# A change to a kernel

A Trainium2 kernel in Tile for eight cores. Each change is traced through the code before it is run; then its result is given, and at the end why.

## The inputs

From the reference program:

~~~python
D_MODEL = 1024
BATCH = 1
SEQ = 1024
DEPTH = 1
HEAD_DIM = 64
HEADS_PER_GROUP = 8
DILATED_GROUPS = ((128, 1), (512, 4), (2048, 16))
N_ATTN_HEADS = HEADS_PER_GROUP * len(DILATED_GROUPS)
ATTN_QKV_WIDTH = N_ATTN_HEADS * HEAD_DIM
ATTN_OUT_WIDTH = HEADS_PER_GROUP * HEAD_DIM
N_FOURIER_GROUPS = 4
FOURIER_GROUP_DIM = 128
FOURIER_WIDTH = N_FOURIER_GROUPS * FOURIER_GROUP_DIM
D_FF = 4 * D_MODEL
NUM_BUCKETS = 32
REL_MAX_DISTANCE = 1024
Q_OFF = 0
K_OFF = Q_OFF + ATTN_QKV_WIDTH
V_OFF = K_OFF + ATTN_QKV_WIDTH
F_OFF = V_OFF + ATTN_QKV_WIDTH
GA_OFF = F_OFF + FOURIER_WIDTH
GF_OFF = GA_OFF + D_MODEL
IN_WIDTH = GF_OFF + D_MODEL
DEEPNORM_ALPHA = (2 * DEPTH) ** 0.25
DEEPNORM_BETA = (8 * DEPTH) ** -0.25
LN_EPS = 1e-5
NEG_INF = -1e30
kernel_name = "hybrid_fourier_dilated_attn_encoder"
_drawn_inputs = setup_float32
def setup_float32(seed: int = 0) -> dict:
    key = jax.random.key(0)
    ks = jax.random.split(key, 16)
    f32 = jnp.float32
    nrm = lambda k, shape, scale: jax.random.normal(k, shape, f32) * scale
    return {
        "x": nrm(ks[0], (BATCH, SEQ, D_MODEL), 1.0),
        "rel_bias": nrm(ks[1], (NUM_BUCKETS, N_ATTN_HEADS), 0.1),
        "w_in": nrm(ks[2], (DEPTH, D_MODEL, IN_WIDTH), D_MODEL ** -0.5),
        "w_fourier_out": nrm(ks[3], (DEPTH, FOURIER_WIDTH, D_MODEL), DEEPNORM_BETA * FOURIER_WIDTH ** -0.5),
        "w_attn_out": nrm(ks[4], (DEPTH, ATTN_OUT_WIDTH, D_MODEL), DEEPNORM_BETA * ATTN_OUT_WIDTH ** -0.5),
        "w_out": nrm(ks[5], (DEPTH, D_MODEL, D_MODEL), DEEPNORM_BETA * D_MODEL ** -0.5),
        "ln1_g": 1.0 + nrm(ks[6], (DEPTH, D_MODEL), 0.02),
        "ln1_b": nrm(ks[7], (DEPTH, D_MODEL), 0.02),
        "w_up": nrm(ks[8], (DEPTH, D_MODEL, D_FF), D_MODEL ** -0.5),
        "b_up": nrm(ks[9], (DEPTH, D_FF), 0.02),
        "w_down": nrm(ks[10], (DEPTH, D_FF, D_MODEL), DEEPNORM_BETA * D_FF ** -0.5),
        "b_down": nrm(ks[11], (DEPTH, D_MODEL), 0.02),
        "ln2_g": 1.0 + nrm(ks[12], (DEPTH, D_MODEL), 0.02),
        "ln2_b": nrm(ks[13], (DEPTH, D_MODEL), 0.02),
    }
def setup_float32(seed=0):
    import zlib
    import numpy as np
    out = dict(_drawn_inputs(seed))
    spreads = {}
    factors = {'rel_bias': 8.0,
     'w_attn_out': 3.436,
     'ln1_b': 2.766,
     'b_up': 4.658,
     'b_down': 3.946,
     'ln2_g': 2.889,
     'ln2_b': 2.747}
    for name, (base, spread) in spreads.items():
        noise = np.random.default_rng([zlib.crc32(name.encode()), seed]).standard_normal(out[name].shape)
        drawn = base * np.exp(spread * noise) if base else spread * noise
        out[name] = __import__('jax').numpy.asarray(drawn.astype(out[name].dtype))
    for name, factor in factors.items():
        out[name] = (out[name] * factor).astype(out[name].dtype)
    return out
def setup_inputs():
    return {k: jnp.asarray(v).astype(jnp.bfloat16) for k, v in setup_float32(0).items()}
~~~

## The kernel

This version passes the check below. Parts that the changes do not touch are left out, as marked.

~~~python
import math
import numpy as np
import ml_dtypes
import concourse.bass as bass
from concourse import mybir
from concourse.masks import make_identity
BF = mybir.dt.bfloat16
F32 = mybir.dt.float32
ACT = mybir.ActivationFunctionType
OP = mybir.AluOpType
GROUPS = [list(range(8))]
ALPHA = 2.0 ** 0.25
EPS = 1e-5
NEG = -1e30
W = 384
CORES = ("core_a", "core_b", "hbm")
def input_shard_spec():
    return {
        "w_fourier_out": (None, None, CORES),
        "w_attn_out": (None, None, CORES),
        "w_up": (None, None, CORES),
        "b_up": (None, CORES),
        "w_down": (None, CORES, None),
    }
# ... lines 25 to 30 left out
def _bias_onehot():
    oh = np.zeros((33, 6, W), np.float32)
    for g, d in enumerate((1, 4, 16)):
        for rev in range(2):
            i = np.arange(W)
            rel = (192 - i) if rev else (i - 192)
            if g < 2:
                b, ok = _buckets(rel * d), np.abs(rel) <= 64
            else:
                b, ok = _buckets(rel // 2 * d), (rel % 2 == 0) & (np.abs(rel) <= 126)
            oh[b[ok], 2 * g + rev, i[ok]] = 1.0
            oh[32, 2 * g + rev, i[~ok]] = NEG
    return oh.reshape(33, 6 * W).astype(ml_dtypes.bfloat16)
def _chan_dft():
    ch = np.arange(64)[:, None]
    t = np.zeros((8, 64, 128), np.float64)
    for c in range(8):
        j = 2 * np.arange(64)[None, :] + c % 2
        a = 2 * np.pi * ((ch * j) % 128) / 128
        t[c, :, 0:64] = np.cos(a) / math.sqrt(128)
        t[c, :, 64:128] = np.sin(a) / math.sqrt(128)
    return t.reshape(8 * 64, 128).astype(ml_dtypes.bfloat16)
def _fold_sign():
    s = np.ones((8, 128), np.float32)
    s[1::2] = -1.0
    return s.reshape(1024, 1)
def _seq_dft():
    s = np.arange(512)
    a = 2 * np.pi * ((s[:, None] * s[None, :]) % 1024) / 1024
    t = np.stack([np.cos(a) / 32, np.sin(a) / 32], 0)
    return t.reshape(1024, 512).astype(ml_dtypes.bfloat16)
def _f32_consts():
    signs = ((1, 1, 1, 1), (1, -1, 1, -1), (1, 1, -1, -1), (1, -1, -1, 1))
    c = np.zeros((4, 128, 128), np.float32)
    for j, sg in enumerate(signs):
        for b in range(4):
            for b2 in range(4):
                for t in range(32):
                    c[j, 32 * b + t, 32 * b2 + t] = sg[b] / 4
    return np.ascontiguousarray(c.transpose(1, 0, 2)).reshape(128, 512)
def _red_onehot():
    c = np.zeros((128, 2, 32), np.float32)
    for s in range(2):
        for p in range(128):
            c[p, s, 16 * s + p % 16] = 1.0
    return c.reshape(128, 64).astype(ml_dtypes.bfloat16)
def _alt():
    r = np.where(np.arange(512) % 2 == 0, 1.0, -1.0) / 32
    return r.reshape(1, 512).astype(ml_dtypes.bfloat16)
def _weave(a, b):
    n, m = len(a), len(b)
    j = 0
    for i, f in enumerate(a):
        f()
        while j < m and (j + 1) * n <= (i + 1) * m:
            b[j]()
            j += 1
    for f in b[j:]:
        f()
def kernel(tc, ins, outs):
    with tc.manual_schedule(engines={mybir.EngineType.PE, mybir.EngineType.Activation, mybir.EngineType.DVE, mybir.EngineType.Pool}):
        _kernel(tc, ins, outs)
def _kernel(tc, ins, outs):
    nc = tc.nc
    out = outs[0]
    pid = nc.sync.partition_id()
    pida = nc.scalar.partition_id()
    oh_d = nc.inline_tensor(_bias_onehot(), name="oh_d")
    cd_d = nc.inline_tensor(_chan_dft(), name="cd_d")
    sd_d = nc.inline_tensor(_seq_dft(), name="sd_d")
    fc_d = nc.inline_tensor(_f32_consts(), name="fc_d")
    ro_d = nc.inline_tensor(_red_onehot(), name="ro_d")
    al_d = nc.inline_tensor(_alt(), name="al_d")
    sg_d = nc.inline_tensor(_fold_sign(), name="sg_d")
    with (
        tc.sbuf_pool(name="sb", bufs=1) as sb,
        tc.sbuf_pool(name="wk", bufs=2) as wk,
        tc.psum_pool(name="ps", bufs=1) as ps,
        tc.tile_pool(name="dr", bufs=1, space=bass.MemoryType.DRAM) as dr,
        nc.allow_non_contiguous_dma(reason="small strided loads"),
        nc.allow_low_precision(reason="bf16 max"),
    ):
        def mm_tile(dt=F32, n=512):
            return ps.tile([128, n], dt, name="mm", tag="mm", bufs=3)
        def s_tile():
            return ps.tile([128, 512], F32, name="s", tag="s", bufs=3)
        def acc_tile():
            return ps.tile([128, 512], F32, name="acc", tag="acc", bufs=1)
        def sm_tile(shape, dt=F32):
            return ps.tile(shape, dt, name="sm", tag="sm", bufs=1)
        wz = sb.tile([128, 512], BF, name="wz")
        nc.vector.memset(wz[:], 0.0)
        def warm(n, w):
            pw = s_tile()
            for i in range(n):
                nc.tensor.matmul(pw[:, 0:w], wz[:, 0:128], wz[:, 0:w], start=True, stop=True, skip_group_check=True)
        warm(24, 128)
        w_in = ins["w_in"][0].rearrange("(k p) c -> p k c", p=128)
        tab = sb.tile([33, 3], BF, name="tab")
        nc.vector.memset(tab[32:33], 1.0)
        nc.sync.dma_start(
            out=tab[0:32],
            in_=ins["rel_bias"].rearrange("b (g h) -> b g h", h=8)[:, :, bass.ds(pid, 1)].rearrange("b g o -> b (g o)"),
        )
        xk = sb.tile([128, 8, 128], BF, name="xk")
        nc.sync.dma_start(out=xk[:], in_=ins["x"][0].rearrange("(t p) d -> p t d", p=128)[:, :, bass.ds(pid * 128, 128)])
        oh = sb.tile([33, 6 * W], BF, name="oh", tag="early2")
        nc.scalar.dma_start(out=oh[:], in_=oh_d[:, :])
        wq = sb.tile([128, 8, 3, 128], BF, name="wq", tag="wqh", bufs=2)
        wv = sb.tile([128, 8, 3, 64], BF, name="wv", tag="wqh", bufs=2)
        def head_cols(sec, g, i):
            o = 1536 * sec + 512 * g
            return w_in[:, :, o:o + 512][:, :, bass.ds(i * 64, 64)]
        for g in range(3):
            for c in range(2):
                nc.sync.dma_start(out=wq[:, :, g, 64 * c:64 * c + 64], in_=head_cols(c, g, pid))
        gb = sb.tile([128, 5, 256], BF, name="gb")
        for i, nm in enumerate(("ln1_g", "ln1_b", "b_down", "ln2_g", "ln2_b")):
            for c in range(4):
                nc.sync.dma_start(out=gb[32 * c:32 * c + 32, i, :], in_=ins[nm][0:1, 256 * c:256 * c + 256].to_broadcast([32, 256]))
        al = sb.tile([1, 512], BF, name="al")
        nc.sync.dma_start(out=al[:], in_=al_d[:, :])
        alc = sb.tile([128, 1], BF, name="alc")
        nc.sync.dma_start(out=alc[:], in_=al_d[0:1, 0:128].rearrange("o p -> p o"))
        bu16 = sb.tile([128, 4], BF, name="bu16")
        nc.sync.dma_start(out=bu16[:], in_=ins["b_up"][0].rearrange("(m p) -> p m", p=128))
        fc = sb.tile([128, 512], F32, name="fc")
        nc.sync.dma_start(out=fc[:], in_=fc_d[:, :])
        ro = sb.tile([128, 2, 32], BF, name="ro")
        nc.sync.dma_start(out=ro[:].rearrange("p s t -> p (s t)"), in_=ro_d[:, :])
        ident = sb.tile([128, 128], BF, name="ident")
        make_identity(nc, ident[:])
        xm = sb.tile([128, 1024], BF, name="xm")
        xT = sb.tile([128, 8, 1024], BF, name="xT", tag="xt")
        big = sb.tile([128, 8, 1024], BF, name="bigr", tag="big")
        mTs = [sb.tile([128, 8, 64], BF, name=f"mTall{h}") for h in range(2)]
        hTs = [sb.tile([128, 8, 512], BF, name=f"hT{h}") for h in range(2)]
        cm = tc.collective(replica_groups=GROUPS, shared_outs=[xT[:], big[:], mTs[0][:], mTs[1][:], hTs[0][:]], sems=9)
        cc = cm.__enter__()
        def send(i, dst, src, cc=cc, **kw):
            inc = cc.remote_dma_broadcast_einops(dst, src, remote_sem=cc.sems[i], **kw)
            cc.wait_inc(cc.sems[i], inc, acquire=[dst])
        ag = dict(repeat="R p f -> S p R f")
        tabr = sb.tile([33, 3, 128], BF, name="tabr")
        nc.vector.tensor_copy(tabr[:], tab[:].unsqueeze(2).to_broadcast([33, 3, 128]))
        px = mm_tile(BF, 1024)
        for t in range(8):
            nc.tensor.transpose(px[:, t * 128:(t + 1) * 128], xk[:, t, :], ident[:])
        nc.vector.tensor_copy(xm[:, 0:256], px[:, 0:256])
        nc.scalar.copy(xm[:, 256:512], px[:, 256:512])
        nc.vector.tensor_copy(xm[:, 512:1024], px[:, 512:1024])
        for i, (a, b) in enumerate(((0, 256), (256, 512), (512, 1024))):
            send(i, xT[:, :, a:b], xm[:, a:b], **ag)
        V = sb.tile([128, 3, 8, 128], BF, name="V")
        nc.gpsimd.memset(V[:, :, :, 64:128], 1.0)
        Q = sb.tile([65, 3, 1024], BF, name="Q")
        K = sb.tile([65, 3, 1024], BF, name="K")
        nc.gpsimd.memset(K[64:65], 1.0)
        mhalf = sb.tile([128, 2], F32, name="mhalf")
        nc.gpsimd.memset(mhalf[:], -0.5)
        svs = [sb.tile([128, 2, 8], F32, name=f"sv{i}") for i in range(6)]
        for sv in svs:
            nc.gpsimd.memset(sv[:], math.sqrt(EPS))
        wf = sb.tile([128, 8, 128], BF, name="wf")
        sg = sb.tile([128, 1], F32, name="sg")
        cd = sb.tile([64, 128], BF, name="cd")
        wg = sb.tile([128, 8, 2, 128], BF, name="wg")
        sd = sb.tile([128, 2, 4, 512], BF, name="sd", tag="sdd")
        wy = sb.tile([128, 8, 128], BF, name="wy")
        wo = sb.tile([128, 8, 1024], BF, name="wo")
        xr = sb.tile([128, 2, 2, 256], BF, name="xr")
        wu = sb.tile([128, 8, 512], BF, name="wu")
        wd = sb.tile([128, 4, 1024], BF, name="wd")
        def load_v():
            for g in range(3):
                nc.scalar.dma_start(out=wv[:, :, g, :], in_=head_cols(2, g, pida))
        def load_f():
            nc.scalar.dma_start(out=wf[:], in_=w_in[:, :, 4608:5120][:, :, bass.ds((pida // 2) * 128, 128)])
            nc.scalar.dma_start(out=sg[:], in_=sg_d[bass.ds(pida * 128, 128), :])
            nc.scalar.dma_start(out=cd[:], in_=cd_d[bass.ds(pida * 64, 64), :])
        def load_sd():
            for f in range(2):
                nc.scalar.dma_start(out=sd[:, f], in_=sd_d[512 * f:512 * f + 512, :].rearrange("(t p) s -> p t s", p=128))
        def load_g():
            for i in range(2):
                nc.scalar.dma_start(out=wg[:, :, i, :], in_=w_in[:, :, 5120 + 1024 * i:6144 + 1024 * i][:, :, bass.ds(pida * 128, 128)])
        def load_y():
            nc.scalar.dma_start(out=wy[0:64], in_=ins["w_attn_out"][0].rearrange("(r e) c -> e r c", e=64))
            for i in range(2):
                nc.scalar.dma_start(
                    out=wy[64:128, i:8:2, :], in_=ins["w_fourier_out"][0].rearrange("(g m p) c -> m p g c", g=4, p=2)[:, i])
        def load_x():
            for h in range(2):
                for c in range(4):
                    nc.scalar.dma_start(
                        out=xr[32 * c:32 * c + 32, h],
                        in_=ins["x"][0, 512 * h:512 * h + 512, 256 * c:256 * c + 256][bass.ds(pida * 64, 64), :].rearrange("(q t) f -> t q f", q=2))
        def load_o():
            for i in range(4):
                nc.scalar.dma_start(out=wo[:, 2 * i:2 * i + 2], in_=ins["w_out"][0, 256 * i:256 * i + 256].rearrange("(k p) c -> p k c", p=128))
        def load_mlp():
            for i in range(2):
                nc.scalar.dma_start(out=wu[:, 4 * i:4 * i + 4], in_=ins["w_up"][0, 512 * i:512 * i + 512].rearrange("(k p) c -> p k c", p=128))
            for i in range(2):
                nc.scalar.dma_start(out=wd[:, 2 * i:2 * i + 2], in_=ins["w_down"][0, 256 * i:256 * i + 256].rearrange("(k p) c -> p k c", p=128))
        vsb = sb.tile([128, 6, W], BF, name="vsb", tag="early")
        for i in range(6):
            p = mm_tile()
            nc.tensor.matmul(p[:, 0:W], tabr[:, i // 2, :], oh[:, i * W:(i + 1) * W], start=True, stop=True)
            if i % 2:
                nc.scalar.activation(vsb[:, i, :], p[:, 0:W], ACT.Copy, scale=8.0)
            else:
                nc.vector.tensor_scalar(vsb[:, i, :], p[:, 0:W], 8.0, None, OP.mult)
        vdr = dr.tile([6, 128 * W], BF, name="vdr")
        nc.scalar.dma_start(out=vdr[:].rearrange("v (p w) -> p v w", p=128), in_=vsb[:])
        toe = vdr[:, 128:128 + 128 * (W - 1)].rearrange("v (p w) -> p v w", w=W - 1)
        BT = sb.tile([128, 6, 256], BF, name="BT")
        nc.gpsimd.dma_start(out=BT[:], in_=toe[:, :, 0:256])
        warm(2, 512)
        def evac_qk(n, g, p):
            nc.scalar.copy(Q[0:64, g, n * 512:(n + 1) * 512], p[0:64, :])
            nc.vector.tensor_copy(K[0:64, g, n * 512:(n + 1) * 512], p[64:128, :])
        def proj_qk(n, g):
            p = mm_tile()
            def mm(k):
                nc.tensor.matmul(p[:], wq[:, k, g, :], xT[:, k, n * 512:(n + 1) * 512], start=k == 0, stop=k == 7)
                if k == 7:
                    evac_qk(n, g, p)
            return [lambda k=k: mm(k) for k in range(8)]
        def toks(t, g, i):
            if g == 0:
                return t[:, 128 * i:128 * i + 128]
            if g == 1:
                s = 512 * (i // 4) + i % 4
                return t[:, s:s + 509:4]
            return t[:, i:i + 1017:8]
        mall = sb.tile([128, 24], F32, name="mall")
        def first_pass(g, i, dst):
            if g == 0:
                lo, hi = max(0, 128 * i - 64), min(1024, 128 * i + 192)
                kk, b0 = K[0:64, 0, lo:hi], lo - (128 * i - 64)
                bias = BT[:, 0, b0:b0 + hi - lo]
                n = hi - lo
            elif g == 1:
                h, r = divmod(i, 4)
                kk = K[0:64, 1, r + 4 * 64 * h:r + 4 * (64 * h + 191) + 1:4]
                bias = BT[:, 2, 64 - 64 * h:256 - 64 * h]
                n = 192
            else:
                kk = toks(K[0:64, 2, :], 2, i)
                bias = BT[:, 4, 64:192]
                n = 128
            nc.tensor.matmul(dst[:, 0:n], toks(Q[0:64, g, :], g, i), kk, start=True, stop=True, skip_group_check=True)
            c = g * 8 + i
            def reduce():
                junk = wk.tile([128, 256], BF, name="junk", tag="junk")
                nc.vector.tensor_tensor_reduce(junk[:, 0:n], dst[:, 0:n], bias, 1.0, NEG, OP.add, OP.max, mall[:, c:c + 1])
            return reduce
        def first_pass_pairs(g):
            def pair(i):
                st = s_tile()
                r0 = first_pass(g, i, st[:, 0:256])
                r1 = first_pass(g, i + 1, st[:, 256:512])
                r0()
                r1()
            return [lambda i=i: pair(i) for i in range(0, 8, 2)]
        def proj_v(g):
            p = mm_tile()
            def mm(i, k):
                nc.tensor.matmul(p[:, 64 * i:64 * i + 64], toks(xT[:, k, :], g, i), wv[:, k, g, :], start=k == 0, stop=k == 7, skip_group_check=True)
                if i == 7 and k == 7:
                    nc.scalar.copy(V[:, g, :, 0:64], p[:].rearrange("p (i c) -> p i c", i=8))
            return [lambda i=i, k=k: mm(i, k) for i in range(8) for k in range(8)]
        def run(*lists):
            for l in lists:
                for f in l:
                    f()
        pq = [mm_tile() for g in range(3)]
        for i in range(2):
            for g in range(3):
                for k in range(8):
                    nc.tensor.matmul(pq[g][:, 256 * i:256 * i + 256], wq[:, k, g, :], xT[:, k, 256 * i:256 * i + 256], start=k == 0, stop=k == 7, skip_group_check=True)
                if i:
                    evac_qk(0, g, pq[g])
                    (load_v, load_f, load_sd)[g]()
        fp0, fp1, fp2 = (first_pass_pairs(g) for g in range(3))
        run(proj_qk(1, 0))
        load_y()
        _weave(proj_qk(1, 1), fp0[0:1])
        _weave(proj_qk(1, 2), fp0[1:2])
        load_g()
        v0, v1, v2 = proj_v(0), proj_v(1), proj_v(2)
        _weave(v0 + v1, fp0[2:] + fp1 + fp2)
        w64 = sb.tile([128, 8, 64], BF, name="w64")
        u_sb = sb.tile([64, 1024], BF, name="u_sb")
        load_x()
        load_o()
        def gate(h, i):
            p = mm_tile()
            for k in range(8):
                nc.tensor.matmul(p[:], wg[:, k, i, :], xT[:, k, 512 * h:512 * h + 512], start=k == 0, stop=k == 7)
            tg = sb.tile([128, 512], BF, name=f"tg{h}{i}")
            nc.scalar.activation(tg[:], p[:], ACT.Tanh, scale=0.5)
            return tg
        mneg = sb.tile([128, 24], BF, name="mneg")
        nc.vector.tensor_scalar(mneg[:], mall[:], -1.0, None, OP.mult)
        pm = sm_tile([24, 128], BF)
        nc.tensor.transpose(pm[:], mneg[:], ident[:])
        mT = sb.tile([24, 128], BF, name="mT")
        nc.vector.tensor_copy(mT[:], pm[:])
        nc.vector.scalar_tensor_tensor(w64[:], wf[:, :, 64:128], sg[:, 0:1], wf[:, :, 0:64], OP.mult, OP.add)
        mrow = sb.tile([65, 24, 128], BF, name="mrow", tag="early")
        nc.sync.dma_start(out=mrow[64:65], in_=mT[:])
        run(v2)
        pu = mm_tile()
        for k in range(8):
            for n in range(2):
                nc.tensor.matmul(pu[64 * n:64 * n + 64, :], w64[:, k, :], xT[:, k, n * 512:(n + 1) * 512], start=k == 0, stop=k == 7, skip_group_check=True)
        mr0 = mrow[64:65, 0:8, :].rearrange("o a b -> o (a b)")
        mr1 = mrow[64:65, 8:16, :].rearrange("o (h r) p -> o h p r", h=2)
        mr2 = mrow[64:65, 16:24, :].rearrange("o r n -> o n r")
        mt = sb.tile([65, 1024], BF, name="mt", tag="early2")
        def union_max(h):
            sl = slice(512 * h, 512 * h + 512)
            nc.vector.tensor_tensor(
                mt[64:65, sl].rearrange("o (p r) -> o p r", r=4), mr0[:, sl].rearrange("o (p r) -> o p r", r=4), mr1[:, h], OP.min)
            nc.vector.tensor_tensor(
                Q[64:65, 0, sl].rearrange("o (n r) -> o n r", r=8), mt[64:65, sl].rearrange("o (n r) -> o n r", r=8), mr2[:, 64 * h:64 * h + 64, :], OP.min)
            nc.scalar.copy(Q[64:65, 1, sl], Q[64:65, 0, sl])
            nc.vector.tensor_copy(Q[64:65, 2, sl], Q[64:65, 0, sl])
# ... lines 361 to 364 left out
        ue = sb.tile([64, 512], BF, name="ue")
        uo = sb.tile([64, 512], BF, name="uo")
        nc.gpsimd.memset(uo[:, 0:1], 0.0)
        nc.gpsimd.tensor_copy(ue[:, 0:1], u_sb[:, 0:1])
        nc.vector.tensor_tensor(ue[:, 1:512], u_sb[:, 1:512], u_sb[:, 1023:512:-1], OP.add)
        nc.vector.tensor_tensor(uo[:, 1:512], u_sb[:, 1:512], u_sb[:, 1023:512:-1], OP.subtract)
        load_mlp()
        aF = sb.tile([128, 1024], BF, name="aF")
        zc = sb.tile([128, 4, 64], BF, name="zc")
        zs = sb.tile([128, 4, 64], BF, name="zs")
        zn = sb.tile([128, 4, 64], BF, name="zn")
        z1 = sb.tile([1, 64], BF, name="z1")
# ... lines 377 to 404 left out
        def regions(h):
            r = []
            for j in range(8):
                lo, hi = max(512 * h, 128 * j - 64), min(512 * h + 512, 128 * j + 192)
                if lo < hi:
                    b0 = lo - (128 * j - 64)
                    r.append((0, j, hi - lo, BT[:, 1, b0:b0 + hi - lo], (lo, 1)))
            for rr in range(4):
                for kt in range(2):
                    lo, hi = max(128 * h, 128 * kt - 64), min(128 * h + 128, 128 * kt + 192)
                    b0 = lo - (128 * kt - 64)
                    r.append((1, kt * 4 + rr, hi - lo, BT[:, 3, b0:b0 + hi - lo], (rr + 4 * lo, 4)))
            for i in range(8):
                r.append((2, i, 64, BT[:, 5, 64 + 64 * h:128 + 64 * h], (512 * h + i, 8)))
            return r
        def view(t, start, step, n):
            return t[:, start:start + step * (n - 1) + 1:step] if step > 1 else t[:, start:start + n]
        def pack(regs):
            banks, cur, used = [], [], 0
            for r in regs:
                if used + r[2] > 512 or (cur and cur[0][0][0] != r[0]):
                    banks.append((cur, used))
                    cur, used = [], 0
                cur.append((r, used))
                used += r[2]
            banks.append((cur, used))
            return banks
        def second_pass(h):
            nc.scalar.preload_act_table_set("natural_log_exp_and_others")
            acc = acc_tile()
            banks = pack(regions(h))
            pts = []
            def scores(bi):
                regs, used = banks[bi]
                st = s_tile()
                for (g, kt, n, bias, (s0, sp)), o in regs:
                    nc.tensor.matmul(st[:, o:o + n], ident[:], bias, start=True, stop=False, skip_group_check=True)
                    nc.tensor.matmul(st[:, o:o + n], toks(K[0:65, g, :], g, kt), view(Q[0:65, g, :], s0, sp, n), start=False, stop=True, skip_group_check=True)
                pt = wk.tile([128, 512], BF, name="pt", tag="pt", bufs=3)
                nc.scalar.activation(pt[:, 0:used], st[:, 0:used], ACT.Exp, scale=0.125)
                pts.append(pt)
            def values(bi):
                regs, used = banks[bi]
                for ri, ((g, kt, n, bias, (s0, sp)), o) in enumerate(regs):
                    nc.tensor.matmul(
                        view(acc[:], s0 - 512 * h, sp, n), V[:, g, kt, :], pts[bi][:, o:o + n],
                        start=bi == 0 and ri == 0, stop=bi == len(banks) - 1 and ri == len(regs) - 1, skip_group_check=True)
            nb = len(banks)
            def step(b):
                if b < nb:
                    scores(b)
                if b >= 2:
                    values(b - 2)
            def divide():
                rec = wk.tile([64, 512], F32, name="rec", tag="rec", bufs=1)
                nc.scalar.activation(rec[:], acc[64:128, :], ACT.Ln)
                nc.scalar.activation(rec[:], rec[:], ACT.Exp, scale=-1.0)
                nc.vector.tensor_tensor(aF[0:64, 512 * h:512 * h + 512], acc[0:64, :], rec[:], OP.mult)
            return [lambda b=b: step(b) for b in range(nb + 2)], divide
        def merge(h):
            ya, yf = mm_tile(), mm_tile()
            c = slice(512 * h, 512 * h + 512)
            for r in range(8):
                nc.tensor.matmul(ya[:], wy[0:64, r, :], big[0:64, r, c], start=r == 0, stop=r == 7)
                nc.tensor.matmul(yf[:], wy[64:128, r, :], big[64:128, r, c], start=r == 0, stop=r == 7)
            m1 = wk.tile([128, 512], BF, name="m1", tag="m1", bufs=1)
            m2 = wk.tile([128, 512], BF, name="m2", tag="m2", bufs=1)
            mg = sb.tile([128, 512], BF, name=f"mg{h}")
            nc.vector.scalar_tensor_tensor(m1[:], tgs[h, 0][:], 1.0, ya[:], OP.add, OP.mult)
            nc.vector.scalar_tensor_tensor(m2[:], tgs[h, 1][:], 1.0, yf[:], OP.add, OP.mult)
            nc.vector.tensor_tensor(mg[:], m1[:], m2[:], OP.add)
            return mg
        def ln_a(r, nq):
            st6 = wk.tile([128, 2, 6], F32, name="st6", tag="st6")
            mv = wk.tile([128, 2, 2], F32, name="mv", tag="mv")
            for q in range(nq):
                nc.vector.bn_stats(st6[:, q, :], r[:, q, :])
            for q in range(nq):
                nc.vector.bn_aggr(mv[:, q, :], st6[:, q, :])
            return mv
        def ln_b(mv, nq):
            pst = sm_tile([128, 2, 8])
            nc.tensor.matmul(pst[:, 0:nq, 0:2], fc[:, 0:128], mv[:, 0:nq, :], start=True, stop=True, skip_group_check=True)
            for j in range(3):
                nc.tensor.matmul(pst[:, 0:nq, 2 + j], fc[:, 128 * (j + 1):128 * (j + 2)], mv[:, 0:nq, 0], start=True, stop=True, skip_group_check=True)
            return pst
        def ln_c(r, nq, gi, dst, sv, pst):
            nc.vector.tensor_copy(sv[:, 0:nq, 0:5], pst[:, 0:nq, 0:5])
            vv = wk.tile([128, 2], F32, name="vv", tag="vv")
            jk = wk.tile([128, 4], F32, name="jk", tag="jk")
            for q in range(nq):
                nc.vector.tensor_tensor_reduce(jk[:], sv[:, q, 2:6], sv[:, q, 2:6], 1.0, sv[:, q, 1:2], OP.mult, OP.add, vv[:, q:q + 1])
            rstd = wk.tile([128, 2], F32, name="rstd", tag="rstd")
            nc.gpsimd.tensor_tensor(rstd[:, 0:nq], vv[:, 0:nq], mhalf[:, 0:nq], OP.pow)
            t = wk.tile([128, 2, 256], F32, name="lnt", tag="lnt", bufs=1)
            for q in range(nq):
                nc.vector.scalar_tensor_tensor(t[:, q, :], r[:, q, :], sv[:, q, 0:1], gb[:, gi, :], OP.subtract, OP.mult)
            for q in range(nq):
                nc.vector.scalar_tensor_tensor(dst[:, q, :], t[:, q, :], rstd[:, q:q + 1], gb[:, gi + 1, :], OP.mult, OP.add)
        hss = [sb.tile([128, 2, 256], BF, name=f"hs{h}") for h in range(2)]
        hls = [sb.tile([128, 8, 64], BF, name=f"hl{h}") for h in range(2)]
        hbs = [sb.tile([128, 2, 256], F32, name=f"hb{h}") for h in range(2)]
        def out_proj(h):
# ... lines 508 to 514 left out
            r1 = wk.tile([128, 2, 256], F32, name="r1", tag="r1")
# ... lines 516 to 530 left out
        def residual2(h):
            for q in range(2):
                nc.vector.scalar_tensor_tensor(hbs[h][:, q, :], hss[h][:, q, :], ALPHA, gb[:, 2, :], OP.mult, OP.add)
# ... lines 534 to 543 left out
        bu = sb.tile([128, 4], F32, name="bu")
        nc.gpsimd.tensor_copy(bu[:], bu16[:])
        xa = sb.tile([128, 2, 512], F32, name="xa")
        nc.gpsimd.tensor_scalar(xa[:], xr[:].rearrange("p h q f -> p h (q f)"), ALPHA, 0.0, OP.mult, OP.add)
        tgs[0, 0] = gate(0, 0)
        tgs[0, 1] = gate(0, 1)
        mg = merge(0)
        send(5, mTs[0][:], mg[:].rearrange("p (s t) -> p s t", s=8), **a2a)
        steps, divide = second_pass(1)
        half = (len(steps) + 1) // 2
        run(steps[0:half])
        r1 = out_proj(0)
        mv = ln_a(r1, 2)
        run(steps[half:])
        divide()
        send(7, big[0:64, :, 512:1024], aF[0:64, 512:1024], **ag)
        pst = ln_b(mv, 2)
# ... lines 561 to 569 left out
        e_all = sb.tile([128, 8, 1024], BF, name="e_all", tag="xt")
        oa = sb.tile([128, 4, 8, 256], BF, name="oa", tag="big")
        dd = sb.tile([128, 4, 1024], BF, name="dd", tag="sdd")
        os_ = sb.tile([128, 4, 256], BF, name="os_")
        h1s = [sb.tile([128, 4, 512], BF, name=f"h1{h}", tag="wqh", bufs=2) for h in range(2)]
        def mlp_up(h, m):
            p = mm_tile()
            for k in range(8):
                nc.tensor.matmul(p[:].rearrange("p (r t) -> p r t", r=8), wu[:, k, m * 128:(m + 1) * 128], hTs[h][:, :, k * 64:(k + 1) * 64], start=k == 0, stop=k == 7)
            a = wk.tile([128, 512], BF, name="a", tag="a")
            nc.scalar.activation(a[:].rearrange("p (s r t) -> p r s t", s=4, r=8), p[:].rearrange("p (r s t) -> p r s t", r=8, s=4), ACT.Relu, bias=bu[:, m:m + 1])
            nc.vector.tensor_tensor(h1s[h][:, m, :], a[:], a[:], OP.mult)
        def mlp_down(cc, h, s, hook=None):
            d = dd[:, s, :]
            for c in range(2):
                p = mm_tile()
                for m in range(4):
                    nc.tensor.matmul(p[:], h1s[h][:, m, 128 * s:128 * s + 128], wd[:, m, 512 * c:512 * c + 512], start=m == 0, stop=m == 3)
                if hook and not c:
                    hook()
                if c:
                    nc.vector.tensor_copy(d[:, 512:1024], p[:])
                else:
                    nc.scalar.copy(d[:, 0:512], p[:])
            i = 4 * h + s
            inc = cc.remote_dma_broadcast_einops(e_all[:, i, :], d, remote_sem=cc.sems[i], rearrange="R (S t) f -> S (R t) f", sizes={"t": 16})
            cc.wait_inc(cc.sems[i], inc, acquire=[e_all[:, i, :]])
        def reduce(pr, h, s):
            for c in range(4):
                nc.tensor.matmul(
                    pr[32 * c:32 * c + 32, 0:256], ro[:, s % 2, :], e_all[:, 4 * h + s, 256 * c:256 * c + 256],
                    start=s % 2 == 0, stop=s % 2 == 1, skip_group_check=True)
        def fin_a(h, q, pr):
            r2 = wk.tile([128, 1, 256], F32, name="r2", tag="r2")
            nc.vector.tensor_tensor(r2[:, 0, :], pr[:, 0:256], hbs[h][:, q, :], OP.add)
            return r2, ln_a(r2, 1)
        def fin_c(cc, h, q, r2, pst):
            i = 2 * h + q
            ln_c(r2, 1, 3, os_[:, i:i + 1, :], svs[2 + i], pst)
            send(8 + i, oa[:, i], os_[:, i, :], cc=cc, **ag)
            for c in range(4):
                o = out[0, 512 * h:512 * h + 512, 256 * c:256 * c + 256].rearrange("(r q t) f -> q t r f", r=8, q=2)
                (nc.scalar if c % 2 and i == 3 else nc.sync).dma_start(out=o[q], in_=oa[32 * c:32 * c + 32, i])
        mlp_up(0, 0)
        r1 = out_proj(1)
        mv = ln_a(r1, 2)
        mlp_up(0, 1)
        pst = ln_b(mv, 2)
# ... lines 618 to 620 left out
        with tc.collective(replica_groups=GROUPS, shared_outs=[e_all[:], oa[:], hTs[1][:]], sems=13, stream="mlp") as cc:
# ... lines 622 to 646 left out
            mlp_down(cc, 1, 2)
            pr = s_tile()
            reduce(pr, 1, 0)
            reduce(pr, 1, 1)
            r2, mv = fin_a(1, 0, pr)
            pst = []
            mlp_down(cc, 1, 3, lambda: pst.append(ln_b(mv, 1)))
            fin_c(cc, 1, 0, r2, pst[0])
            pr = s_tile()
            reduce(pr, 1, 2)
            reduce(pr, 1, 3)
            r2, mv = fin_a(1, 1, pr)
            pst = ln_b(mv, 1)
            fin_c(cc, 1, 1, r2, pst)
~~~

## The check

Each version is built for the chip and then run in the instruction-level simulator with its race detector on. The run must end, and the outputs must be finite and agree with the reference within bounds. A version can fail by a data race, a semaphore race, a deadlock, NaN or inf, wrong values, a read of memory that it has not written, or a refusal by the build. The simulator fills memory that was never written with NaN and refuses most reads of bytes that still belong to an earlier tile. Tile gives a tile its slot at its first write; tiles of one tag take their slots in the order in which the code first writes them, while other ready work may be reordered; a deadlock over slots is found when the kernel is built.

## Change 1, to the kernel above

~~~diff
--- before.py
+++ after.py
@@ -60,14 +60,15 @@
     t = np.stack([np.cos(a) / 32, np.sin(a) / 32], 0)
     return t.reshape(1024, 512).astype(ml_dtypes.bfloat16)
 def _f32_consts():
-    signs = ((1, 1, 1, 1), (1, -1, 1, -1), (1, 1, -1, -1), (1, -1, -1, 1))
-    c = np.zeros((4, 128, 128), np.float32)
-    for j, sg in enumerate(signs):
-        for b in range(4):
-            for b2 in range(4):
-                for t in range(32):
-                    c[j, 32 * b + t, 32 * b2 + t] = sg[b] / 4
-    return np.ascontiguousarray(c.transpose(1, 0, 2)).reshape(128, 512)
+    c = np.zeros((128, 131), np.float32)
+    for b in range(4):
+        for b2 in range(4):
+            for t in range(32):
+                c[32 * b + t, 32 * b2 + t] = 0.25
+    for j, sg in enumerate(((1, -1, 1, -1), (1, 1, -1, -1), (1, -1, -1, 1))):
+        for p in range(128):
+            c[p, 128 + j] = sg[p // 32]
+    return c
 def _red_onehot():
     c = np.zeros((128, 2, 32), np.float32)
     for s in range(2):
@@ -88,13 +89,12 @@
     for f in b[j:]:
         f()
 def kernel(tc, ins, outs):
-    with tc.manual_schedule(engines={mybir.EngineType.PE, mybir.EngineType.Activation, mybir.EngineType.DVE, mybir.EngineType.Pool}):
+    with tc.manual_schedule():
         _kernel(tc, ins, outs)
 def _kernel(tc, ins, outs):
     nc = tc.nc
     out = outs[0]
     pid = nc.sync.partition_id()
-    pida = nc.scalar.partition_id()
     oh_d = nc.inline_tensor(_bias_onehot(), name="oh_d")
     cd_d = nc.inline_tensor(_chan_dft(), name="cd_d")
     sd_d = nc.inline_tensor(_seq_dft(), name="sd_d")
@@ -134,30 +134,15 @@
         )
         xk = sb.tile([128, 8, 128], BF, name="xk")
         nc.sync.dma_start(out=xk[:], in_=ins["x"][0].rearrange("(t p) d -> p t d", p=128)[:, :, bass.ds(pid * 128, 128)])
-        oh = sb.tile([33, 6 * W], BF, name="oh", tag="early2")
+        oh = sb.tile([33, 6 * W], BF, name="oh")
         nc.scalar.dma_start(out=oh[:], in_=oh_d[:, :])
         wq = sb.tile([128, 8, 3, 128], BF, name="wq", tag="wqh", bufs=2)
         wv = sb.tile([128, 8, 3, 64], BF, name="wv", tag="wqh", bufs=2)
-        def head_cols(sec, g, i):
-            o = 1536 * sec + 512 * g
-            return w_in[:, :, o:o + 512][:, :, bass.ds(i * 64, 64)]
-        for g in range(3):
+        def load_qk(g):
             for c in range(2):
-                nc.sync.dma_start(out=wq[:, :, g, 64 * c:64 * c + 64], in_=head_cols(c, g, pid))
-        gb = sb.tile([128, 5, 256], BF, name="gb")
-        for i, nm in enumerate(("ln1_g", "ln1_b", "b_down", "ln2_g", "ln2_b")):
-            for c in range(4):
-                nc.sync.dma_start(out=gb[32 * c:32 * c + 32, i, :], in_=ins[nm][0:1, 256 * c:256 * c + 256].to_broadcast([32, 256]))
-        al = sb.tile([1, 512], BF, name="al")
-        nc.sync.dma_start(out=al[:], in_=al_d[:, :])
-        alc = sb.tile([128, 1], BF, name="alc")
-        nc.sync.dma_start(out=alc[:], in_=al_d[0:1, 0:128].rearrange("o p -> p o"))
-        bu16 = sb.tile([128, 4], BF, name="bu16")
-        nc.sync.dma_start(out=bu16[:], in_=ins["b_up"][0].rearrange("(m p) -> p m", p=128))
-        fc = sb.tile([128, 512], F32, name="fc")
-        nc.sync.dma_start(out=fc[:], in_=fc_d[:, :])
-        ro = sb.tile([128, 2, 32], BF, name="ro")
-        nc.sync.dma_start(out=ro[:].rearrange("p s t -> p (s t)"), in_=ro_d[:, :])
+                o = 1536 * c + 512 * g
+                nc.sync.dma_start(out=wq[:, :, g, 64 * c:64 * c + 64], in_=w_in[:, :, o:o + 512][:, :, bass.ds(pid * 64, 64)])
+        load_qk(0)
         ident = sb.tile([128, 128], BF, name="ident")
         make_identity(nc, ident[:])
         xm = sb.tile([128, 1024], BF, name="xm")
@@ -171,16 +156,17 @@
             inc = cc.remote_dma_broadcast_einops(dst, src, remote_sem=cc.sems[i], **kw)
             cc.wait_inc(cc.sems[i], inc, acquire=[dst])
         ag = dict(repeat="R p f -> S p R f")
-        tabr = sb.tile([33, 3, 128], BF, name="tabr")
-        nc.vector.tensor_copy(tabr[:], tab[:].unsqueeze(2).to_broadcast([33, 3, 128]))
         px = mm_tile(BF, 1024)
         for t in range(8):
             nc.tensor.transpose(px[:, t * 128:(t + 1) * 128], xk[:, t, :], ident[:])
         nc.vector.tensor_copy(xm[:, 0:256], px[:, 0:256])
+        nc.vector.memset(wq[0:1, 0, 1, 0:1], 0.0)
         nc.scalar.copy(xm[:, 256:512], px[:, 256:512])
         nc.vector.tensor_copy(xm[:, 512:1024], px[:, 512:1024])
         for i, (a, b) in enumerate(((0, 256), (256, 512), (512, 1024))):
             send(i, xT[:, :, a:b], xm[:, a:b], **ag)
+        load_qk(1)
+        load_qk(2)
         V = sb.tile([128, 3, 8, 128], BF, name="V")
         nc.gpsimd.memset(V[:, :, :, 64:128], 1.0)
         Q = sb.tile([65, 3, 1024], BF, name="Q")
@@ -201,52 +187,61 @@
         xr = sb.tile([128, 2, 2, 256], BF, name="xr")
         wu = sb.tile([128, 8, 512], BF, name="wu")
         wd = sb.tile([128, 4, 1024], BF, name="wd")
-        def load_v():
-            for g in range(3):
-                nc.scalar.dma_start(out=wv[:, :, g, :], in_=head_cols(2, g, pida))
-        def load_f():
-            nc.scalar.dma_start(out=wf[:], in_=w_in[:, :, 4608:5120][:, :, bass.ds((pida // 2) * 128, 128)])
-            nc.scalar.dma_start(out=sg[:], in_=sg_d[bass.ds(pida * 128, 128), :])
-            nc.scalar.dma_start(out=cd[:], in_=cd_d[bass.ds(pida * 64, 64), :])
-        def load_sd():
-            for f in range(2):
-                nc.scalar.dma_start(out=sd[:, f], in_=sd_d[512 * f:512 * f + 512, :].rearrange("(t p) s -> p t s", p=128))
-        def load_g():
-            for i in range(2):
-                nc.scalar.dma_start(out=wg[:, :, i, :], in_=w_in[:, :, 5120 + 1024 * i:6144 + 1024 * i][:, :, bass.ds(pida * 128, 128)])
-        def load_y():
-            nc.scalar.dma_start(out=wy[0:64], in_=ins["w_attn_out"][0].rearrange("(r e) c -> e r c", e=64))
-            for i in range(2):
-                nc.scalar.dma_start(
-                    out=wy[64:128, i:8:2, :], in_=ins["w_fourier_out"][0].rearrange("(g m p) c -> m p g c", g=4, p=2)[:, i])
-        def load_x():
+        for g in range(3):
+            o = 3072 + 512 * g
+            nc.sync.dma_start(out=wv[:, :, g, :], in_=w_in[:, :, o:o + 512][:, :, bass.ds(pid * 64, 64)])
+        vsb = sb.tile([1, 6, W], BF, name="vsb")
+        for i in range(6):
+            p = mm_tile()
+            nc.tensor.matmul(p[0:1, 0:W], tab[:, i // 2:i // 2 + 1], oh[:, i * W:(i + 1) * W], start=True, stop=True)
+            if i % 2:
+                nc.scalar.activation(vsb[:, i, :], p[0:1, 0:W], ACT.Copy, scale=8.0)
+            else:
+                nc.vector.tensor_scalar(vsb[:, i, :], p[0:1, 0:W], 8.0, None, OP.mult)
+        vdr = dr.tile([6, W], BF, name="vdr")
+        nc.scalar.dma_start(out=vdr[:].unsqueeze(0), in_=vsb[:])
+        BT = sb.tile([128, 6, 256], BF, name="BT")
+        va = vdr[:]
+        nc.scalar.dma_start(out=BT[:], in_=bass.AP(va.tensor, va.offset + 128, [[-1, 128], [W, 6], [1, 256]]))
+        nc.sync.dma_start(out=wf[:], in_=w_in[:, :, 4608:5120][:, :, bass.ds((pid // 2) * 128, 128)])
+        nc.sync.dma_start(out=sg[:], in_=sg_d[bass.ds(pid * 128, 128), :])
+        nc.sync.dma_start(out=cd[:], in_=cd_d[bass.ds(pid * 64, 64), :])
+        al = sb.tile([1, 512], BF, name="al")
+        nc.sync.dma_start(out=al[:], in_=al_d[:, :])
+        alc = sb.tile([128, 1], BF, name="alc")
+        nc.sync.dma_start(out=alc[:], in_=al_d[0:1, 0:128].rearrange("o p -> p o"))
+        for f in range(2):
+            nc.sync.dma_start(out=sd[:, f], in_=sd_d[512 * f:512 * f + 512, :].rearrange("(t p) s -> p t s", p=128))
+        for i in range(2):
+            nc.sync.dma_start(out=wg[:, :, i, :], in_=w_in[:, :, 5120 + 1024 * i:6144 + 1024 * i][:, :, bass.ds(pid * 128, 128)])
+        nc.sync.dma_start(out=wy[0:64], in_=ins["w_attn_out"][0].rearrange("(r e) c -> e r c", e=64))
+        for i in range(2):
+            nc.sync.dma_start(
+                out=wy[64:128, i:8:2, :], in_=ins["w_fourier_out"][0].rearrange("(g m p) c -> m p g c", g=4, p=2)[:, i])
+        gb = sb.tile([128, 5, 256], BF, name="gb")
+        for i, nm in enumerate(("ln1_g", "ln1_b", "b_down", "ln2_g", "ln2_b")):
+            nc.sync.dma_start(
+                out=gb[:, i, :].rearrange("(c r) f -> c r f", c=4),
+                in_=ins[nm].rearrange("o (c f) -> c o f", c=4).to_broadcast([4, 32, 256]))
+        bu16 = sb.tile([128, 4], BF, name="bu16")
+        nc.sync.dma_start(out=bu16[:], in_=ins["b_up"][0].rearrange("(m p) -> p m", p=128))
+        fc = sb.tile([128, 131], F32, name="fc")
+        nc.sync.dma_start(out=fc[:], in_=fc_d[:, :])
+        ro = sb.tile([128, 2, 32], BF, name="ro")
+        nc.sync.dma_start(out=ro[:].rearrange("p s t -> p (s t)"), in_=ro_d[:, :])
+        def load_late():
+            nc.gpsimd.memset(xr[0:1, 0, 0, 0:1], 0.0)
             for h in range(2):
                 for c in range(4):
-                    nc.scalar.dma_start(
+                    nc.sync.dma_start(
                         out=xr[32 * c:32 * c + 32, h],
-                        in_=ins["x"][0, 512 * h:512 * h + 512, 256 * c:256 * c + 256][bass.ds(pida * 64, 64), :].rearrange("(q t) f -> t q f", q=2))
-        def load_o():
+                        in_=ins["x"][0, 512 * h:512 * h + 512, 256 * c:256 * c + 256][bass.ds(pid * 64, 64), :].rearrange("(q t) f -> t q f", q=2))
             for i in range(4):
-                nc.scalar.dma_start(out=wo[:, 2 * i:2 * i + 2], in_=ins["w_out"][0, 256 * i:256 * i + 256].rearrange("(k p) c -> p k c", p=128))
-        def load_mlp():
+                nc.sync.dma_start(out=wo[:, 2 * i:2 * i + 2], in_=ins["w_out"][0, 256 * i:256 * i + 256].rearrange("(k p) c -> p k c", p=128))
             for i in range(2):
-                nc.scalar.dma_start(out=wu[:, 4 * i:4 * i + 4], in_=ins["w_up"][0, 512 * i:512 * i + 512].rearrange("(k p) c -> p k c", p=128))
+                nc.sync.dma_start(out=wu[:, 4 * i:4 * i + 4], in_=ins["w_up"][0, 512 * i:512 * i + 512].rearrange("(k p) c -> p k c", p=128))
             for i in range(2):
-                nc.scalar.dma_start(out=wd[:, 2 * i:2 * i + 2], in_=ins["w_down"][0, 256 * i:256 * i + 256].rearrange("(k p) c -> p k c", p=128))
-        vsb = sb.tile([128, 6, W], BF, name="vsb", tag="early")
-        for i in range(6):
-            p = mm_tile()
-            nc.tensor.matmul(p[:, 0:W], tabr[:, i // 2, :], oh[:, i * W:(i + 1) * W], start=True, stop=True)
-            if i % 2:
-                nc.scalar.activation(vsb[:, i, :], p[:, 0:W], ACT.Copy, scale=8.0)
-            else:
-                nc.vector.tensor_scalar(vsb[:, i, :], p[:, 0:W], 8.0, None, OP.mult)
-        vdr = dr.tile([6, 128 * W], BF, name="vdr")
-        nc.scalar.dma_start(out=vdr[:].rearrange("v (p w) -> p v w", p=128), in_=vsb[:])
-        toe = vdr[:, 128:128 + 128 * (W - 1)].rearrange("v (p w) -> p v w", w=W - 1)
-        BT = sb.tile([128, 6, 256], BF, name="BT")
-        nc.gpsimd.dma_start(out=BT[:], in_=toe[:, :, 0:256])
-        warm(2, 512)
+                nc.sync.dma_start(out=wd[:, 2 * i:2 * i + 2], in_=ins["w_down"][0, 256 * i:256 * i + 256].rearrange("(k p) c -> p k c", p=128))
         def evac_qk(n, g, p):
             nc.scalar.copy(Q[0:64, g, n * 512:(n + 1) * 512], p[0:64, :])
             nc.vector.tensor_copy(K[0:64, g, n * 512:(n + 1) * 512], p[64:128, :])
@@ -305,26 +300,29 @@
             for l in lists:
                 for f in l:
                     f()
-        pq = [mm_tile() for g in range(3)]
+        def proj_qk0(g, i, p):
+            for k in range(8):
+                nc.tensor.matmul(p[:, 256 * i:256 * i + 256], wq[:, k, g, :], xT[:, k, 256 * i:256 * i + 256], start=k == 0, stop=k == 7, skip_group_check=True)
+            if i:
+                evac_qk(0, g, p)
+        pq = [mm_tile() for g in range(2)]
         for i in range(2):
-            for g in range(3):
-                for k in range(8):
-                    nc.tensor.matmul(pq[g][:, 256 * i:256 * i + 256], wq[:, k, g, :], xT[:, k, 256 * i:256 * i + 256], start=k == 0, stop=k == 7, skip_group_check=True)
-                if i:
-                    evac_qk(0, g, pq[g])
-                    (load_v, load_f, load_sd)[g]()
+            for g in range(2):
+                proj_qk0(g, i, pq[g])
         fp0, fp1, fp2 = (first_pass_pairs(g) for g in range(3))
-        run(proj_qk(1, 0))
-        load_y()
-        _weave(proj_qk(1, 1), fp0[0:1])
-        _weave(proj_qk(1, 2), fp0[1:2])
-        load_g()
+        run(proj_qk(1, 0), proj_qk(1, 1))
+        fp01 = fp0 + fp1
+        p = mm_tile()
+        proj_qk0(2, 0, p)
+        run(fp01[0:1])
+        proj_qk0(2, 1, p)
+        run(fp01[1:2])
+        _weave(proj_qk(1, 2), fp01[2:4])
         v0, v1, v2 = proj_v(0), proj_v(1), proj_v(2)
-        _weave(v0 + v1, fp0[2:] + fp1 + fp2)
+        _weave(v0 + v1, fp01[4:] + fp2)
+        nc.scalar.preload_act_table_set("natural_log_exp_and_others")
         w64 = sb.tile([128, 8, 64], BF, name="w64")
         u_sb = sb.tile([64, 1024], BF, name="u_sb")
-        load_x()
-        load_o()
         def gate(h, i):
             p = mm_tile()
             for k in range(8):
@@ -339,8 +337,8 @@
         mT = sb.tile([24, 128], BF, name="mT")
         nc.vector.tensor_copy(mT[:], pm[:])
         nc.vector.scalar_tensor_tensor(w64[:], wf[:, :, 64:128], sg[:, 0:1], wf[:, :, 0:64], OP.mult, OP.add)
-        mrow = sb.tile([65, 24, 128], BF, name="mrow", tag="early")
-        nc.sync.dma_start(out=mrow[64:65], in_=mT[:])
+        mrow = sb.tile([65, 24, 128], BF, name="mrow")
+        nc.scalar.dma_start(out=mrow[64:65], in_=mT[:])
         run(v2)
         pu = mm_tile()
         for k in range(8):
@@ -349,7 +347,7 @@
         mr0 = mrow[64:65, 0:8, :].rearrange("o a b -> o (a b)")
         mr1 = mrow[64:65, 8:16, :].rearrange("o (h r) p -> o h p r", h=2)
         mr2 = mrow[64:65, 16:24, :].rearrange("o r n -> o n r")
-        mt = sb.tile([65, 1024], BF, name="mt", tag="early2")
+        mt = sb.tile([65, 1024], BF, name="mt")
         def union_max(h):
             sl = slice(512 * h, 512 * h + 512)
             nc.vector.tensor_tensor(
@@ -368,7 +366,7 @@
         nc.gpsimd.tensor_copy(ue[:, 0:1], u_sb[:, 0:1])
         nc.vector.tensor_tensor(ue[:, 1:512], u_sb[:, 1:512], u_sb[:, 1023:512:-1], OP.add)
         nc.vector.tensor_tensor(uo[:, 1:512], u_sb[:, 1:512], u_sb[:, 1023:512:-1], OP.subtract)
-        load_mlp()
+        load_late()
         aF = sb.tile([128, 1024], BF, name="aF")
         zc = sb.tile([128, 4, 64], BF, name="zc")
         zs = sb.tile([128, 4, 64], BF, name="zs")
@@ -430,7 +428,6 @@
             banks.append((cur, used))
             return banks
         def second_pass(h):
-            nc.scalar.preload_act_table_set("natural_log_exp_and_others")
             acc = acc_tile()
             banks = pack(regions(h))
             pts = []
@@ -476,17 +473,17 @@
             return mg
         def ln_a(r, nq):
             st6 = wk.tile([128, 2, 6], F32, name="st6", tag="st6")
-            mv = wk.tile([128, 2, 2], F32, name="mv", tag="mv")
+            mv = wk.tile([128, 2, 5], F32, name="mv", tag="mv")
             for q in range(nq):
                 nc.vector.bn_stats(st6[:, q, :], r[:, q, :])
             for q in range(nq):
-                nc.vector.bn_aggr(mv[:, q, :], st6[:, q, :])
+                nc.vector.bn_aggr(mv[:, q, 0:2], st6[:, q, :])
+            nc.vector.tensor_tensor(
+                mv[:, 0:nq, 2:5], mv[:, 0:nq, 0:1].to_broadcast([128, nq, 3]), fc[:, 128:131].unsqueeze(1).to_broadcast([128, nq, 3]), OP.mult)
             return mv
         def ln_b(mv, nq):
-            pst = sm_tile([128, 2, 8])
-            nc.tensor.matmul(pst[:, 0:nq, 0:2], fc[:, 0:128], mv[:, 0:nq, :], start=True, stop=True, skip_group_check=True)
-            for j in range(3):
-                nc.tensor.matmul(pst[:, 0:nq, 2 + j], fc[:, 128 * (j + 1):128 * (j + 2)], mv[:, 0:nq, 0], start=True, stop=True, skip_group_check=True)
+            pst = sm_tile([128, 2, 5])
+            nc.tensor.matmul(pst[:, 0:nq, :], fc[:, 0:128], mv[:, 0:nq, :], start=True, stop=True)
             return pst
         def ln_c(r, nq, gi, dst, sv, pst):
             nc.vector.tensor_copy(sv[:, 0:nq, 0:5], pst[:, 0:nq, 0:5])
@@ -549,6 +546,7 @@
         tgs[0, 1] = gate(0, 1)
         mg = merge(0)
         send(5, mTs[0][:], mg[:].rearrange("p (s t) -> p s t", s=8), **a2a)
+        nc.scalar.preload_act_table_set("natural_log_exp_and_others")
         steps, divide = second_pass(1)
         half = (len(steps) + 1) // 2
         run(steps[0:half])
@@ -579,14 +577,12 @@
             a = wk.tile([128, 512], BF, name="a", tag="a")
             nc.scalar.activation(a[:].rearrange("p (s r t) -> p r s t", s=4, r=8), p[:].rearrange("p (r s t) -> p r s t", r=8, s=4), ACT.Relu, bias=bu[:, m:m + 1])
             nc.vector.tensor_tensor(h1s[h][:, m, :], a[:], a[:], OP.mult)
-        def mlp_down(cc, h, s, hook=None):
+        def mlp_down(cc, h, s):
             d = dd[:, s, :]
             for c in range(2):
                 p = mm_tile()
                 for m in range(4):
                     nc.tensor.matmul(p[:], h1s[h][:, m, 128 * s:128 * s + 128], wd[:, m, 512 * c:512 * c + 512], start=m == 0, stop=m == 3)
-                if hook and not c:
-                    hook()
                 if c:
                     nc.vector.tensor_copy(d[:, 512:1024], p[:])
                 else:
@@ -649,9 +645,9 @@
             reduce(pr, 1, 0)
             reduce(pr, 1, 1)
             r2, mv = fin_a(1, 0, pr)
-            pst = []
-            mlp_down(cc, 1, 3, lambda: pst.append(ln_b(mv, 1)))
-            fin_c(cc, 1, 0, r2, pst[0])
+            mlp_down(cc, 1, 3)
+            pst = ln_b(mv, 1)
+            fin_c(cc, 1, 0, r2, pst)
             pr = s_tile()
             reduce(pr, 1, 2)
             reduce(pr, 1, 3)
~~~

### Trace

1. The diff, in order.
- `_f32_consts`: [128,512] becomes [128,131], an averaging matrix plus three sign columns.
- `manual_schedule()` loses its engine list, and `pida` goes.
- `oh`, `vsb`, `mrow` and `mt` leave the tags early/early2; `tabr` goes.
- `wq` loads are split by `load_qk`, with a DVE `memset` of `wq[0:1, 0, 1, 0:1]` between.
- The weight loads move from the ACT queue to the SP queue; `load_late` adds a Pool `memset` on `xr`.
- The bias row is a [1,6,W] tile, `vdr` is [6,W], and `BT` is read through a hand-built `bass.AP`.
- `gb` is loaded by five DMAs with a rearranged destination, instead of twenty.
- The `proj_qk0` order changes, on PSUM tag mm (3 slots).
- `preload_act_table_set` moves.
- The `mrow` DMA goes from SP to ACT.
- `ln_a`/`ln_b`: `mv` grows to [128,2,5], and one matmul replaces four.
- `mlp_down` loses its hook.

2. LayerNorm constants. The old matrix j held `sg[b] / 4` at row 32b+t, so its product is the sum over b of sg[b]·mean_b/4. Now `c[p, 128 + j] = sg[p // 32]`, and `mv[:, 0:nq, 2:5]` is mean times sign, multiplied by 0.25. At p=40 the sign is -1 in old matrix 1 and in the new column j=0. `bn_aggr` fills columns 0:2 and the `tensor_tensor` fills 2:5, so every column that the matmul reads is written. Output columns 0..4 match `pst[:, 0:nq, 0:5]` in `ln_c`. For nq=2 the matmul has 10 columns and one bank. Both DVE inputs are in SBUF starting at partition 0. Values are equal.

3. Bias row. Is the hand-built pattern equal to the old one? Old: `toe[p, w]` is flat 128 + p·383 + w = p·384 + (128 - p + w), that is v[128-p+w]. New: offset 128 with `[[-1, 128], [W, 6], [1, 256]]` gives v·384 + 128 - p + j. First: p=0, v=0, j=0 gives 128. Middle: p=64, v=3, j=100 gives 1152+164=1316. Lowest: p=127 gives 1. Highest: 1920+128+255=2303, below 2304. The values agree and stay in bounds. The source is DRAM, so the partition rule for SBUF operands does not bind it; the destination `BT[:]` has 128 partitions in dim 0. The Skill does not say whether a negative DRAM step is accepted. The read must wait for the `vdr` write's completion: both name the tensor of `vdr`, and dependency tracking is Tile's job.

4. The bias matmul has K=33, M=1, N=384: `tab[:, i // 2:i // 2 + 1]` against `oh[:, i * W:(i + 1) * W]`. `tab[32:33]` is set by the memset and rows 0:32 by the DMA. Only `p[0:1, 0:W]` is read. It is legal and fully written.

5. `wq` ordering. Slot 0 of wqh is first written by `load_qk(0)`; the memset then touches g=1, and `load_qk(1)` overwrites that element. It waits on the DVE memset, which waits on the transposes, which wait on `xk`, an earlier SP DMA. No cycle. `wv` takes slot 1, and `h1s` come later as before.

6. SP and ACT queues. `load_late` puts `xr` behind a Pool memset, which follows Pool's copy of `u_sb[:, 0:1]`. That needs `pu`, `wf`, `sg` and the first `xT`; the loads of `wf`, `sg` and of the `xk` behind `xT` are all earlier on SP. On ACT, the `mrow` DMA waits for `mT`, which comes from DVE and the PE transpose placed before `run(v2)`; neither waits on a later ACT instruction. No cycle shows.

7. PSUM tag mm. `pq` has two tiles, then `proj_qk(1, 0)` takes the third. `proj_qk(1, 1)` needs `pq[0]` evacuated, and `evac_qk(0, 0, ...)` was issued earlier. Then `p` for g=2 waits on `pq[1]`, also evacuated earlier. `first_pass_pairs(0)` and `(1)` need groups 0 and 1 complete: `run(proj_qk(1, 0), proj_qk(1, 1))` precedes `fp01[0:1]`. `fp2` runs after `proj_qk(1, 2)`. Each reader has its writer ahead.

8. SBUF space, in bytes per partition, with 32-byte padding, for the printed tiles.
- First part of sb, `wz` to `wd`: 1024+32+2048+4608+12288+256+2048+16384+16384+2048+16384+18432+32+384+2048+32+256+4096+8192+2048+16384+2048+8192+8192 = 143840.
- `vsb` to `ro`: 4608+3072+1024+32+2560+32+544+128 = 12000.
- `mall` to `z1`: 96+1024+2048+4096+64+256+6144+2048+2048+2048+1536+128 = 21536.
- `mg`, `hs`, `hl`, `hb`, `bu`, `xa`, `os_`: 2048+2048+2048+4096+32+4096+2048 = 16416.
- wk: 1024+3072+2048+2048+128+128+192+2048+4096+2048+2048 = 18880.
Total 212672 against about 212,800, a margin of about 150 bytes. Left-out lines may add tiles; nothing printed crosses the limit, so this remains a risk and no finding.

9. The `gb` load. Destination: `gb[:, i, :].rearrange("(c r) f -> c r f", c=4)`. A `gb` row is 5·256 = 1280 elements, so the pattern is [[32·1280, 4], [1280, 32], [1, 256]] from i·256. Dim 0 names partitions 0, 32, 64, 96; dim 1 steps one whole partition, 32 times. Can a DMA walk that? The Trainium skill's page "DMA: Bandwidth & Descriptors" says that an SBUF-side pattern whose non-leading dim steps whole partitions mis-addresses: the partition comes from dim 0 only, and later steps are applied inside that partition's row.

10. Trips by hand under that rule, i=0, c=0. r=0 lands on partition 0, bytes 0..511 of `gb`: right. r=1 belongs on partition 1, but lands on partition 0 at byte 2560, past the 2560-byte row. r=31 lands at byte 79360 of partition 0. Partitions 1..31, 33..63, 65..95 and 97..127 of `gb` get nothing. The old code used `gb[32 * c:32 * c + 32, i, :]`, where dim 0 alone carries the 32 partitions.

11. Could the two dims fold into one? By step and count alone, 32·1280 and 1280 on the destination would make [1280, 128]. The source is `to_broadcast([4, 32, 256])` with steps 256, 0, 1, whose first two dims do not fold; the destination is taken here as it is written, with the split. The page names one exemption, a destination walked through a DGE shape register; nothing here asks for it. `xr`, by contrast, is still loaded per `xr[32 * c:32 * c + 32, h]`, within the rule.

12. The remaining places. In `mlp_down`, the hook's work is now `pst = ln_b(mv, 1)` after the call; `mv` has 2 slots and `sm` one, and `fin_c` reads it before the next `ln_b`. The table preload now stands after the first passes and again before `second_pass(1)`, after the Tanh gates; it affects which table is resident, not values as printed.

13. Weighing. The bias pattern, LayerNorm, queues and PSUM order close. Space is tight but unproven. The `gb` destination breaks a stated operand rule in each of its five DMAs, on every schedule. It would be met at the build if the pattern is checked there; otherwise as stray writes and unwritten `gb` partitions. If the pattern is taken flat, the version would pass. The forecast is refusal of that operand, held with moderate confidence; the tight space leans the same way.

Verdict before the run: the build refuses it (chance of passing: 40 in 100).

### Result

The version was refused by the build.

~~~text
ValueError: I-239: neuron-cc cannot compile the DMA traced at kernel.py:256. Its source access pattern on vdr_236 is [[-1, 128], [384, 6], [1, 256]] ([step, count] in elements, after Bass reshaped it to match the other side), starting at element 128. Dim 0 has a step of -1, and only a later dim may step backwards through DRAM. Issue one DMA for each step of dim 0, or copy in forward order and reorder afterwards (a matmul with a flipped identity reverses the partitions of finite values).
~~~

## Trying a fix

The message refuses the source of the `BT` load: `[[-1, 128], [384, 6], [1, 256]]` from element 128. Partition p reads element 384v + 128 - p + j, so dim 0 steps backwards. The line with `bass.AP` set this off; step 3 found its values and bounds right, but they are not the obstacle. The repair tried here uses a forward step. With 128 copies of each row in DRAM, spaced 384, a step of 383 lands on the same values; the M=1 matmul and [1,6,W] row stay. Copying from `vdr` inside DRAM needs no SBUF. The five `gb` loads also have an addressing fault, found in steps 9 and 10: their dim 1 steps 32 whole partitions. They are traced later, so this message could hide it; dim 0 alone must carry the partitions.

~~~diff
--- before.py
+++ after.py
@@ -202,6 +202,8 @@
         nc.scalar.dma_start(out=vdr[:].unsqueeze(0), in_=vsb[:])
         BT = sb.tile([128, 6, 256], BF, name="BT")
-        va = vdr[:]
-        nc.scalar.dma_start(out=BT[:], in_=bass.AP(va.tensor, va.offset + 128, [[-1, 128], [W, 6], [1, 256]]))
+        vrp = dr.tile([6, 128 * W], BF, name="vrp")
+        nc.scalar.dma_start(out=vrp[:].rearrange("v (p w) -> p v w", p=128), in_=vdr[:].unsqueeze(0).to_broadcast([128, 6, W]))
+        toe = vrp[:, 128:128 + 128 * (W - 1)].rearrange("v (p w) -> p v w", w=W - 1)
+        nc.scalar.dma_start(out=BT[:], in_=toe[:, :, 0:256])
         nc.sync.dma_start(out=wf[:], in_=w_in[:, :, 4608:5120][:, :, bass.ds((pid // 2) * 128, 128)])
         nc.sync.dma_start(out=sg[:], in_=sg_d[bass.ds(pid * 128, 128), :])
@@ -221,7 +223,6 @@
         gb = sb.tile([128, 5, 256], BF, name="gb")
         for i, nm in enumerate(("ln1_g", "ln1_b", "b_down", "ln2_g", "ln2_b")):
-            nc.sync.dma_start(
-                out=gb[:, i, :].rearrange("(c r) f -> c r f", c=4),
-                in_=ins[nm].rearrange("o (c f) -> c o f", c=4).to_broadcast([4, 32, 256]))
+            for c in range(4):
+                nc.sync.dma_start(out=gb[32 * c:32 * c + 32, i, :], in_=ins[nm][0:1, 256 * c:256 * c + 256].to_broadcast([32, 256]))
         bu16 = sb.tile([128, 4], BF, name="bu16")
         nc.sync.dma_start(out=bu16[:], in_=ins["b_up"][0].rearrange("(m p) -> p m", p=128))
~~~

The `BT` source becomes [[383, 128], [49152, 6], [1, 256]] from element 128, forward in every dim, with p·384 + 128 - p + j as before. The copy repeats only its source and writes each element of `vrp` once; Tile orders the three DMAs through `vdr` and `vrp`. No SBUF is added. The `gb` destinations are those that passed before. The main risk is step 8's small margin, which left-out tiles may exceed. A pass is likelier than not. Chance of passing: 72 in 100.

The patched version passed the check.

The run confirms that with both hunks the version builds, agrees with the reference and fits in SBUF; it was not run on a chip. The patch cures the fault for the check: the source of `BT` now steps forward, with the same values. `vdr` stays [6, W], but `BT` no longer reads it directly: the patch adds the [6, 128 * W] tile `vrp` and one DMA to fill it. It also gives up the five-DMA `gb` load. No run tested the `gb` hunk alone, so its need is not proven. No other printed DMA has a backward dim 0.

## Why change 1 failed

The rule that decides the case comes from the message: a DMA's DRAM source may step backwards in a later dim, but not in dim 0. Bounds and values do not enter into it. Before the change, each row stood 128 times in `vdr`, and `toe` read the copies with row length `W - 1`, which moved one element back per partition by a forward step.

On a chip. The build refuses this version, so no program exists and nothing reaches a chip.

The trace in hindsight. It reached the outcome by a wrong cause. Step 3 quoted the deciding pattern, computed it correctly and left "whether a negative DRAM step is accepted" open.

Step 13 is false in "The bias pattern, LayerNorm, queues and PSUM order close": step 3 had not closed the bias pattern, and the build refuses it. Step 13 is also false in "The forecast is refusal of that operand": the refusal names the source of the `BT` load, not `gb`. So is its "If the pattern is taken flat, the version would pass": the `BT` load is refused however the `gb` destination is read. The DMA page cited in step 9 says of such a `gb` destination that it builds and runs but mis-addresses, which speaks against a refusal.

The 212672 total in step 8 recounts correctly for the printed tiles. The patched version adds no SBUF tile and passed, so the left-out lines do not break the limit.

The results settle the negative step. The `gb` form of the change never got past the build, and the patched version no longer has it, so whether the check would object to it stays open.

To carry over. When a change gives a DMA a new DRAM access pattern, hand-built or not, check the sign of the dim 0 step as well as bounds and values; this build refuses a backward dim 0, and a doubt left open about it must be carried into the verdict.
